# A change to a kernel

A Trainium2 kernel in Tile for eight cores. Each change is traced through the code before it is run; then its result is given, and at the end why.

## The inputs

From the reference program:

~~~python
D_MODEL = 1024
BATCH = 1
SEQ = 256
DEPTH = 2
HEAD_DIM = 64
N_MIXERS = 4
N_HEADS = D_MODEL // (N_MIXERS * HEAD_DIM)
W_A = N_HEADS * HEAD_DIM
W_B = N_HEADS * HEAD_DIM
W_C = N_HEADS * HEAD_DIM
W_D = N_HEADS * HEAD_DIM
D_MIX = W_A + W_B + W_C + W_D
IN_COLS = 3 * W_A + 2 * W_B + 3 * W_C + 3 * W_D
MOBA_BLOCK = 256
MOBA_TOPK = 3
MOBA_Q_CHUNK = 32
SGU_CHUNK = 128
CONV_WIDTH = 3
DILATED_PATTERNS = ((128, 1), (512, 4), (2048, 16))
D_FF = 2816
N_EXPERTS = 8
TOP_K = 2
MOE_BLOCK = 256
N_DENSE = (DEPTH + 1) // 2
N_MOE = DEPTH // 2
RMS_EPS = 1e-6
LN_EPS = 1e-5
ATTN_SCALE = HEAD_DIM ** -0.5
kernel_name = 'hybrid_moba_sgu_conv_dilated_moe_block'
_drawn_inputs = setup_float32
def setup_float32(seed: int = 0) -> dict:
    key = jax.random.key(0)
    ks = jax.random.split(key, 18)
    def nrm(k, shape, scale):
        return jax.random.normal(k, shape, jnp.float32) * scale
    return {
        'x': nrm(ks[0], (BATCH, SEQ, D_MODEL), 1.0),
        'g_mix': 1.0 + nrm(ks[1], (DEPTH, D_MODEL), 0.02),
        'w_in': nrm(ks[2], (DEPTH, D_MODEL, IN_COLS), D_MODEL ** -0.5),
        'sgu_ln_g': 1.0 + nrm(ks[3], (DEPTH, W_B), 0.02),
        'sgu_w': nrm(ks[4], (DEPTH, N_HEADS, SGU_CHUNK, SGU_CHUNK), SGU_CHUNK ** -0.5),
        'sgu_b': nrm(ks[5], (DEPTH, N_HEADS, SGU_CHUNK), 0.02),
        'conv_w': nrm(ks[6], (DEPTH, CONV_WIDTH, W_C), CONV_WIDTH ** -0.5),
        'w_out': nrm(ks[7], (DEPTH, D_MIX, D_MODEL), D_MIX ** -0.5),
        'g_ffn': 1.0 + nrm(ks[8], (DEPTH, D_MODEL), 0.02),
        'dense_w_gate': nrm(ks[9], (N_DENSE, D_MODEL, D_FF), D_MODEL ** -0.5),
        'dense_w_up': nrm(ks[10], (N_DENSE, D_MODEL, D_FF), D_MODEL ** -0.5),
        'dense_w_down': nrm(ks[11], (N_DENSE, D_FF, D_MODEL), D_FF ** -0.5),
        'router_w': nrm(ks[12], (N_MOE, D_MODEL, N_EXPERTS), D_MODEL ** -0.5),
        'moe_w_gate': nrm(ks[13], (N_MOE, N_EXPERTS, D_MODEL, D_FF), D_MODEL ** -0.5),
        'moe_w_up': nrm(ks[14], (N_MOE, N_EXPERTS, D_MODEL, D_FF), D_MODEL ** -0.5),
        'moe_w_down': nrm(ks[15], (N_MOE, N_EXPERTS, D_FF, D_MODEL), D_FF ** -0.5),
        'g_final': 1.0 + nrm(ks[16], (D_MODEL,), 0.02),
    }
def setup_float32(seed=0):
    import zlib
    import numpy as np
    out = dict(_drawn_inputs(seed))
    spreads = {}
    factors = {'sgu_ln_g': 3.694, 'sgu_b': 3.52, 'g_final': 2.862}
    for name, (base, spread) in spreads.items():
        noise = np.random.default_rng([zlib.crc32(name.encode()), seed]).standard_normal(out[name].shape)
        drawn = base * np.exp(spread * noise) if base else spread * noise
        out[name] = __import__('jax').numpy.asarray(drawn.astype(out[name].dtype))
    for name, factor in factors.items():
        out[name] = (out[name] * factor).astype(out[name].dtype)
    return out
def setup_inputs():
    return {k: jnp.asarray(v).astype(jnp.bfloat16) for k, v in setup_float32(0).items()}
~~~

## The kernel

This version passes the check below. Lines that stand in the diff are not repeated here, as marked.

~~~python
import numpy as np
import concourse.bass as bass
from concourse import mybir
BF = mybir.dt.bfloat16
F32 = mybir.dt.float32
I32 = mybir.dt.int32
ACTF = mybir.ActivationFunctionType
ALU = mybir.AluOpType
AX = mybir.AxisListType
ALL = ("core_a", "core_b", "hbm")
CAP = 96
NEG = -1.0e30
def input_shard_spec():
    return {
        "conv_w": (None, None, ALL),
        "sgu_ln_g": (None, ALL),
        "w_out": (None, None, ALL),
        "dense_w_gate": (None, None, ALL),
        "dense_w_up": (None, None, ALL),
        "dense_w_down": (None, None, ALL),
        "moe_w_gate": (None, ALL, None, None),
        "moe_w_up": (None, ALL, None, None),
        "moe_w_down": (None, ALL, None, None),
    }
def _tables():
    i = np.arange(256)[:, None]
    j = np.arange(256)[None, :]
    d = i - j
    causal = d >= 0
    cnt_d = (causal & (d <= 128)).astype(int) + (causal & (d % 4 == 0)) + (causal & (d % 16 == 0))
    per_core = np.zeros((8, 128, 384 + 8 + 1), np.float32)
    for c in range(8):
        cnt = causal.astype(int) if c < 4 else cnt_d
        b = np.where(cnt > 0, np.log(np.maximum(cnt, 1)), NEG).astype(np.float32)
# ... lines 35 to 55 stand in the diff
    with tc.sbuf_pool(name="sb", bufs=1) as sb, tc.psum_pool(name="ps", bufs=1) as ps, \
            tc.sbuf_pool(name="wk", bufs=1) as wk:
# ... lines 58 to 131 stand in the diff
        mgs = ins["moe_w_gate"][0, 0].rearrange("(t p) f -> p t f", p=128)
# ... lines 133 to 176 stand in the diff
        rxy = sb.tile([128, 2, 8, 256], BF, name="rxy", tag="m3")
        ry = [rxy[:, 0], recv_tile([128, 8, 256], BF, "ry1")[:]]
        rx = [rxy[:, 1], recv_tile([128, 8, 256], BF, "rx1")[:]]
        rss = [recv_tile([128, 8, 2], F32, f"rss{n}") for n in range(2)]
        ract = sb.tile([128, 3, 8, 256], BF, name="ract", tag="m0")
        rxt = recv_tile([128, 8, 2, 128], BF, "rxt")
        rlg = recv_tile([128, 8, 18], F32, "rlg")
        rfs = recv_tile([128, 8, 2], F32, "rfs")
        bufs = [*rst, rxy, ry[1], rx[1], *rss, ract, rxt, rlg, rfs]
        rmo, rfin = ry[1], rxt
        NS = 2 + 2 + 2 + 2 + 3 + 2 + 1 + 2
        with tc.collective(replica_groups=GROUP, shared_outs=[b[:] for b in bufs], sems=NS) as cc:
            sems = list(cc.sems)
            def gather(dst, src):
                s = sems.pop(0)
                inc = cc.remote_dma_broadcast_einops(dst, src, remote_sem=s, repeat="R p f -> S p R f")
                cc.wait_inc(s, inc, acquire=[dst])
            def rstd_from(ss, name):
                r = wk.tile([128, 2], F32, name=name)
                V.tensor_scalar(r[:], ss, 1e-6, None, ALU.add)
                G.tensor_tensor(r[:], r[:], negh[:], ALU.pow)
                return r
            def bcast(r, name):
                dg = wk.tile([128, 2, 128], F32, name="dg")
                pb = ps.tile([128, 256], F32, name="pb", tag="pb")
                for t in range(2):
                    V.tensor_scalar(dg[:, t, :], identf, r[:, t:t + 1], None, ALU.mult)
                    T.matmul(pb[:, t * 128:(t + 1) * 128], onesf, dg[:, t, :], start=True, stop=True)
                rb = wk.tile([128, 256], F32, name="rbc")
                S.copy(rb[:], pb[:])
                return rb
            def send_x(n, psum, resid_in, gcol, resid_out):
                rg = wk.tile([128, 256], F32, name="rg", tag="rg")
                V.tensor_scalar(rg[:], resid_in[:], gslf[:, gcol:gcol + 1], None, ALU.mult)
                xg = wk.tile([128, 256], BF, name="xg")
                V.scalar_tensor_tensor(xg[:], psum[:], gslf[:, gcol:gcol + 1], rg[:], ALU.mult, ALU.add)
                gather(rx[n], xg[:])
                V.tensor_tensor(resid_out[:], psum[:], resid_in[:], ALU.add)
                sq = wk.tile([128, 256], BF, name="sq")
                V.tensor_tensor(sq[:], resid_out[:], resid_out[:], ALU.mult)
                pss = ps.tile([128, 2], F32, name="pss", tag="pb")
                for t in range(2):
                    T.matmul(pss[:, t:t + 1], sq[:, t * 128:(t + 1) * 128], onesb[:, 0:1], start=True, stop=True)
                ss = wk.tile([128, 2], F32, name="ss")
                S.mul(ss[:], pss[:], 1.0 / 1024.0)
                gather(rss[n][:], ss[:])
            def recv_rstd(n):
                s = wk.tile([128, 2], F32, name="ssr")
# ... lines 225 to 231 stand in the diff
            xT0 = sb.tile([128, 8, 256], BF, name="xT0", tag="A")
            for k in range(8):
                px = ps.tile([128, 256], BF, name="px", tag=f"p{k % 2}")
# ... lines 235 to 273 stand in the diff
                T.matmul(psc[:, 128:384], qT[:, 128:256], kT[:, :], start=True, stop=True)
                sc = wk.tile([128, 384], F32, name="sc", tag="u4")
                nm = wk.tile([128, 2], F32, name="nm")
                pr = wk.tile([128, 384], BF, name="pr")
                zz = wk.tile([128, 2], F32, name="zz")
                dz = wk.tile([128, 2, 128], BF, name="dz")
                rz = wk.tile([128, 2], F32, name="rz")
                for t, (a, b) in enumerate([(0, 128), (128, 384)]):
                    V.tensor_tensor_reduce(sc[:, a:b], psc[:, a:b], bias[:, a:b], -1.0, 3.0e38, ALU.add, ALU.min,
                                           nm[:, t:t + 1])
                    S.activation(pr[:, a:b], sc[:, a:b], ACTF.Exp, scale=-1.0, bias=nm[:, t:t + 1],
                                 accum_out=zz[:, t:t + 1])
                    V.reciprocal(rz[:, t:t + 1], zz[:, t:t + 1])
                    V.tensor_scalar(dz[:, t, :], ident[:], rz[:, t:t + 1], None, ALU.mult)
                ppt = ps.tile([128, 384], F32, name="ppt", tag="p6")
                T.matmul(ppt[:, 0:128], pr[:, 0:128], dz[:, 0, :], start=True, stop=True)
                T.matmul(ppt[:, 128:256], pr[:, 128:256], dz[:, 1, :], start=True, stop=True)
                T.matmul(ppt[:, 256:384], pr[:, 256:384], dz[:, 1, :], start=True, stop=True)
                pT = wk.tile([128, 384], BF, name="pT")
                S.copy(pT[:], ppt[:])
                po = ps.tile([64, 256], F32, name="po", tag="p0")
# ... lines 295 to 319 stand in the diff
                for t in range(2):
                    V.tensor_scalar(vn[:, t, :], vB[:, t, :], mean[:, t:t + 1], var[:, t:t + 1], ALU.subtract, ALU.mult)
                psv = ps.tile([128, 256], F32, name="psv", tag="p1")
                for t in range(2):
# ... lines 324 to 339 stand in the diff
                m = 128 if j < 2 else 96
                pgu = ps.tile([128, 2, 256], F32, name="pgu", tag=f"p{3 + j}")
                for n, w in enumerate((wg, wu)):
                    for k in range(8):
                        lw = w[:, k, j:256:2] if j < 2 else w[:, k, 256:352]
                        T.matmul(pgu[0:m, n, :], lw, rx[0][:, k, :], start=k == 0, stop=k == 7)
                gs = wk.tile([128, 2, 256], F32, name="gs", tag="u1")
                V.tensor_tensor(gs[0:m], pgu[0:m], rb1[0:m].unsqueeze(1).broadcast_to([m, 2, 256]), ALU.mult)
                sl = wk.tile([128, 256], F32, name="sl", tag="u3", bufs=2)
                S.activation(sl[0:m], gs[0:m, 0, :], ACTF.Silu)
                at = wk.tile([128, 256], BF, name="at", bufs=2)
                V.tensor_tensor(at[0:m], sl[0:m], gs[0:m, 1, :], ALU.mult)
                gather(ract[0:m, j, :, :], at[0:m, :])
            px2 = ps.tile([128, 256], F32, name="px2", tag="p2")
            n = 0
            for j in range(3):
                m = 128 if j < 2 else 96
                for R in range(8):
# ... lines 358 to 371 stand in the diff
                    T.matmul(px3[:, t, :], ry[1][:, R, t * 128:(t + 1) * 128], wo[1][:, R, :], start=R == 0, stop=R == 7)
            px3T = ps.tile([128, 256], F32, name="px3T", tag="p3")
            for R in range(8):
                T.matmul(px3T[:], wo[1][:, R, :], ry[1][:, R, :], start=R == 0, stop=R == 7)
            x3 = sb.tile([128, 2, 128], F32, name="x3")
            V.tensor_tensor(x3[:], px3[:], res2t[:], ALU.add)
            xg3 = sb.tile([128, 2, 128], BF, name="xg3")
            gbc = gbf[:, 0, :].unsqueeze(1).broadcast_to([128, 2, 128])
            V.tensor_tensor(xg3[:], x3[:], gbc, ALU.mult)
            gather(rxt[:].rearrange("p R t c -> p R (t c)"), xg3[:].rearrange("p t c -> p (t c)"))
            lgs = wk.tile([128, 18], F32, name="lgs")
            jk3 = wk.tile([128, 128], F32, name="jk3")
            for t in range(2):
                S.activation(jk3[:], x3[:, t, :], ACTF.Square, scale=1.0 / 32.0, accum_out=lgs[:, 16 + t:17 + t])
            x3g = wk.tile([128, 256], F32, name="x3g", tag="rg")
            V.tensor_tensor(x3g[:], px3T[:], resid2[:], ALU.add)
            V.tensor_scalar(x3g[:], x3g[:], gslf[:, 3:4], None, ALU.mult)
            plg = ps.tile([128, 16], F32, name="plg", tag="pb")
            for t in range(2):
                T.matmul(plg[:, t * 8:(t + 1) * 8], x3g[:, t * 128:(t + 1) * 128], rtrf[:], start=True, stop=True)
            V.tensor_copy(lgs[:, 0:16], plg[:])
            gather(rlg[:], lgs[:])
            lsum = wk.tile([128, 18], F32, name="lsum")
            V.tensor_reduce(lsum[:], rlg[:].rearrange("p R t -> p t R"), axis=AX.X, op=ALU.add)
            rstd3 = rstd_from(lsum[:, 16:18], "rstd3")
            h3 = sb.tile([128, 8, 2, 128], BF, name="h3", tag="A")
            for t in range(2):
                S.activation(h3[:, :, t, :], rxt[:, :, t, :], ACTF.Copy, scale=rstd3[:, t:t + 1])
            lg = wk.tile([128, 2, 8], F32, name="lg")
            m8 = wk.tile([128, 2, 8], F32, name="m8")
            own = wk.tile([128, 2], F32, name="own")
            dd = wk.tile([128, 2, 2], F32, name="dd")
            sel = wk.tile([128, 2], F32, name="sel")
            selb = wk.tile([128, 2], BF, name="selb")
            jk8 = wk.tile([128, 8], F32, name="jk8")
            for t in range(2):
                V.tensor_scalar(lg[:, t, :], lsum[:, t * 8:(t + 1) * 8], rstd3[:, t:t + 1], None, ALU.mult)
                V.max(m8[:, t, :], lg[:, t, :])
                V.tensor_tensor_reduce(jk8[:], lg[:, t, :], emask, 1.0, 0.0, ALU.mult, ALU.add, own[:, t:t + 1])
                V.tensor_scalar(dd[:, t, 0:1], own[:, t:t + 1], m8[:, t, 0:1], None, ALU.subtract)
                V.tensor_scalar(dd[:, t, 1:2], m8[:, t, 1:2], m8[:, t, 0:1], None, ALU.subtract)
                V.tensor_scalar(sel[:, t:t + 1], own[:, t:t + 1], m8[:, t, 1:2], None, ALU.is_ge)
            V.tensor_copy(selb[:], sel[:])
            ee = wk.tile([128, 2, 2], F32, name="ee")
            S.activation(ee[:], dd[:], ACTF.Exp)
            gate = wk.tile([128, 2], F32, name="gate")
            V.tensor_scalar(gate[:], ee[:, :, 1], 1.0, None, ALU.add)
            V.reciprocal(gate[:], gate[:])
            V.tensor_tensor(gate[:], gate[:], ee[:, :, 0], ALU.mult)
            prk = ps.tile([128, 4], F32, name="prk", tag="pb")
            T.matmul(prk[:, 0:1], tri[:], selb[:, 0:1], start=True, stop=True)
            T.matmul(prk[:, 1:2], tri[:], selb[:, 1:2], start=True, stop=False)
            T.matmul(prk[:, 1:2], onesb[:], selb[:, 0:1], start=False, stop=True)
            T.matmul(prk[:, 2:3], onesb[:], selb[:, 0:1], start=True, stop=False)
            T.matmul(prk[:, 2:3], onesb[:], selb[:, 1:2], start=False, stop=True)
            rank = wk.tile([128, 2], F32, name="rank")
            V.tensor_copy(rank[:], prk[:, 0:2])
            cnt_i = wk.tile([128, 1], I32, name="cnt_i")
            V.tensor_copy(cnt_i[:], prk[:, 2:3])
            part = sb.tile([128, 8, 2, 128], BF, name="part", tag="B")
            def expert_pass(i):
                P = wk.tile([128, 2, CAP], BF, name="P")
                PG = wk.tile([128, 2, CAP], BF, name="PG")
                for t in range(2):
                    V.tensor_scalar(P[:, t, :], iot[:, i * CAP:(i + 1) * CAP], rank[:, t:t + 1], sel[:, t:t + 1],
                                    ALU.is_equal, ALU.mult)
                    V.tensor_scalar(PG[:, t, :], P[:, t, :], gate[:, t:t + 1], None, ALU.mult)
                hg = wk.tile([128, 8, CAP], BF, name="hg", tag="u4")
                for q in range(2):
                    ph = ps.tile([128, 4, CAP], F32, name="ph", tag=f"p{q}")
                    for k in range(4):
                        for t in range(2):
                            T.matmul(ph[:, k, :], h3[:, q * 4 + k, t, :], P[:, t, :], start=t == 0, stop=t == 1)
                    V.tensor_copy(hg[:, q * 4:q * 4 + 4, :], ph[:])
                pgt = ps.tile([CAP, 256], BF, name="pgt", tag="pb")
                for t in range(2):
                    T.transpose(pgt[:, t * 128:(t + 1) * 128], PG[:, t, :], ident[:])
                SC = wk.tile([CAP, 256], BF, name="SC")
                S.copy(SC[:], pgt[:])
                act = wk.tile([128, 22, CAP], BF, name="act", tag="u1")
                for fi, (a, b) in enumerate(FG):
                    nt = (b - a) // 128
                    pg = ps.tile([128, 4, CAP], F32, name="pg", tag=f"p{2 + 2 * (fi % 2)}")
                    pu = ps.tile([128, 4, CAP], F32, name="pu", tag=f"p{3 + 2 * (fi % 2)}")
                    for (pp, w) in ((pg, mg), (pu, mu)):
                        for j in range(nt):
                            for k in range(8):
                                T.matmul(pp[:, j, :], w[:, k, a + j * 128:a + (j + 1) * 128], hg[:, k, :],
                                         start=k == 0, stop=k == 7)
                    sg = wk.tile([128, 4, CAP], F32, name="sg", tag="u3", bufs=2)
                    S.activation(sg[:, 0:nt, :], pg[:, 0:nt, :], ACTF.Silu)
                    V.tensor_tensor(act[:, a // 128:b // 128, :], sg[:, 0:nt, :], pu[:, 0:nt, :], ALU.mult)
                for h in range(2):
                    py = ps.tile([CAP, 512], F32, name="py", tag="p6")
                    for f in range(22):
                        T.matmul(py[:], act[:, f, :], md[f][:, h * 512:(h + 1) * 512], start=f == 0, stop=f == 21)
                    yv = wk.tile([CAP, 512], BF, name="yv", bufs=2)
                    V.tensor_copy(yv[:], py[:])
                    for t in range(2):
                        pp = ps.tile([128, 4, 128], F32, name="pp", tag=f"p{t}")
                        T.matmul(pp[:].rearrange("p a b -> p (a b)"), SC[:, t * 128:(t + 1) * 128], yv[:], start=True, stop=True)
                        if i == 0:
# ... lines 474 to 486 stand in the diff
            cnt = nc.values_load(cnt_i[0:1, 0:1], min_val=0, max_val=256) if hasattr(nc, "values_load") else None
            if cnt is not None:
                with tc.If(cnt > CAP):
                    expert_pass(1)
                    with tc.If(cnt > 2 * CAP):
                        expert_pass(2)
            s = sems.pop(0)
            inc = cc.remote_dma_broadcast_einops(rmo, part[:].rearrange("p S t c -> p S (t c)"), remote_sem=s,
                                                 rearrange="R p S f -> S p R f")
            cc.wait_inc(s, inc, acquire=[rmo])
            pm = ps.tile([128, 256], F32, name="pm", tag="p2")
            for R in range(8):
                T.matmul(pm[:], ident[:], rmo[:, R, :], start=R == 0, stop=R == 7)
            x4 = sb.tile([128, 2, 128], F32, name="x4")
            V.tensor_tensor(x4[:].rearrange("p t c -> p (t c)"), pm[:], x3[:].rearrange("p t c -> p (t c)"), ALU.add)
            x4g = sb.tile([128, 2, 128], BF, name="x4g")
            V.tensor_tensor(x4g[:], x4[:], gbf[:, 1, :].unsqueeze(1).broadcast_to([128, 2, 128]), ALU.mult)
            gather(rfin[:].rearrange("p R t c -> p R (t c)"), x4g[:].rearrange("p t c -> p (t c)"))
            fs = wk.tile([128, 2], F32, name="fs")
            for t in range(2):
                S.activation(jk3[:], x4[:, t, :], ACTF.Square, scale=1.0 / 32.0, accum_out=fs[:, t:t + 1])
            gather(rfs[:], fs[:])
            fsum = wk.tile([128, 2], F32, name="fsum")
            V.tensor_reduce(fsum[:], rfs[:].rearrange("p R t -> p t R"), axis=AX.X, op=ALU.add)
            rf = rstd_from(fsum[:], "rf")
            ot = sb.tile([128, 2, 8, 128], BF, name="ot", tag="A")
            V.tensor_scalar(ot[:, 0], rfin[:, :, 0, :], rf[:, 0:1], None, ALU.mult)
            S.activation(ot[:, 1], rfin[:, :, 1, :], ACTF.Copy, scale=rf[:, 1:2])
            od = outs[0][0].rearrange("(t p) (R c) -> p t R c", p=128, c=128)
            Y.dma_start(out=od[:, 0], in_=ot[:, 0])
            S.dma_start(out=od[:, 1], in_=ot[:, 1])
~~~

## The check

Each version is built for the chip and then run in the instruction-level simulator with its race detector on. The run must end, and the outputs must be finite and agree with the reference within bounds. A version can fail by a data race, a semaphore race, a deadlock, NaN or inf, wrong values, a read of memory that it has not written, or a refusal by the build. The simulator fills memory that was never written with NaN and refuses most reads of bytes that still belong to an earlier tile. Tile gives a tile its slot at its first write; tiles of one tag take their slots in the order in which the code first writes them, while other ready work may be reordered; a deadlock over slots is found when the kernel is built. The race detector takes semaphore waits and drains, with what follows from them, as order. Queue order serves between TensorE's matmuls and transposes, except in the row-tile case below; on another engine it does not order a compute instruction's write after an earlier compute instruction's read, whatever the distance. It also counts as data races, when nothing orders them, two engines on one PSUM bank and 32-partition quadrant, reads included; two matmuls from different row tiles of one tiling mode into one bank and quadrant; and two Pool instructions in which different Q7 cores both read or both write the same 16 partitions, the cores being counted from each operand's start partition. A wait on an engine's compute instruction covers its earlier compute instructions. Most reads of SBUF or PSUM bytes last written under another tensor's name are refused, padding included.

## Change 1, to the kernel above

~~~diff
--- before.py
+++ after.py
@@ -35,21 +35,13 @@
         per_core[c, :, 0:128] = b[0:128, 0:128]
         per_core[c, :, 128:384] = b[128:256, :]
         per_core[c, :, 384 + c] = 1.0
-    com = np.zeros((128, 4, 128), np.float32)
-    p = np.arange(128)[:, None]
-    f = np.arange(128)[None, :]
-    com[:, 0, :] = p == f
-    com[:, 1, :] = p < f
-    com[:, 2, :] = 1.0
-    com[:, 3, :] = p <= f
-    return per_core, com
+    return per_core
 def kernel(tc, ins, outs):
     nc = tc.nc
     V, S, G, T, Y = nc.vector, nc.scalar, nc.gpsimd, nc.tensor, nc.sync
     GROUP = [list(range(8))]
-    per_core_np, com_np = _tables()
+    per_core_np = _tables()
     t_core = nc.inline_tensor(per_core_np, name="tab_core")
-    t_com = nc.inline_tensor(com_np, name="tab_com")
     SYNC = mybir.DependencyInfo(mybir.DependencyClass.Sync, mybir.DependencyReason.DATA)
     def after(dma, inst):
         tc.add_manual_dep(dma.ins, inst.ins.name, SYNC, reason="pace")
@@ -58,74 +50,66 @@
         pid = Y.partition_id()
         x_tok = sb.tile([128, 2, 1024], BF, name="x_tok", tag="B")
         Y.dma_start(out=x_tok[:], in_=ins["x"][0].rearrange("(t p) d -> p t d", p=128))
-        com = sb.tile([128, 4, 128], F32, name="com")
-        S.dma_start(out=com[:], in_=t_com[:])
-        gm, gf = [], []
-        gall = sb.tile([128, 4, 8], BF, name="gall")
-        for n, (nm, l) in enumerate([("g_mix", 0), ("g_ffn", 0), ("g_mix", 1), ("g_ffn", 1)]):
-            S.dma_start(out=gall[:, n, :], in_=ins[nm][l].rearrange("(t p) -> p t", p=128),
-                        allow_slow_non_contiguous=True)
+        gr = sb.tile([32, 128], BF, name="gr")
+        S.dma_start(out=gr[0:16, :], in_=ins["g_mix"][:].rearrange("l (t p) -> (l t) p", p=128))
+        S.dma_start(out=gr[16:32, :], in_=ins["g_ffn"][:].rearrange("l (t p) -> (l t) p", p=128))
         wi = [sb.tile([128, 8, 352], BF, name=f"wi{l}", tag=f"m{5 + l}") for l in range(2)]
         def load_wi(l):
             w = ins["w_in"][l].rearrange("(t p) d -> p t d", p=128)
             hb = pid * 64 + (pid // 4) * 1792
-            r = []
+            for t in range(0, 8, 4):
+                Y.dma_start(out=wi[l][:, t:t + 4, 192:224], in_=w[:, t:t + 4, bass.ds(pid * 32 + 1024, 32)])
+            for n in (2, 0, 1):
+                Y.dma_start(out=wi[l][:, :, n * 64:(n + 1) * 64], in_=w[:, :, bass.ds(hb + n * 256, 64)])
+            Y.dma_start(out=wi[l][:, :, 224:256], in_=w[:, :, bass.ds(pid * 32 + 768, 32)])
             for n in range(3):
-                r.append(Y.dma_start(out=wi[l][:, :, n * 64:(n + 1) * 64], in_=w[:, :, bass.ds(hb + n * 256, 64)]))
-            r.append(Y.dma_start(out=wi[l][:, :, 192:224], in_=w[:, :, bass.ds(pid * 32 + 1024, 32)]))
-            r.append(Y.dma_start(out=wi[l][:, :, 224:256], in_=w[:, :, bass.ds(pid * 32 + 768, 32)]))
-            for n in range(3):
-                r.append(Y.dma_start(out=wi[l][:, :, 256 + 32 * n:288 + 32 * n],
-                                     in_=w[:, :, bass.ds(pid * 32 + 1280 + 256 * n, 32)]))
-            return r
+                Y.dma_start(out=wi[l][:, :, 256 + 32 * n:288 + 32 * n],
+                            in_=w[:, :, bass.ds(pid * 32 + 1280 + 256 * n, 32)])
         load_wi(0)
+        gpid = G.partition_id()
         core = sb.tile([128, 393], F32, name="core")
         Y.dma_start(out=core[:], in_=t_core[bass.ds(pid, 1)].rearrange("o p f -> p (o f)"))
         bias = core[:, 0:384]
         emask = core[:, 384:392]
-        wsg, bsg, cw, lng = [], [], [], []
+        wsg2 = sb.tile([128, 2, 128], BF, name="wsg2")
+        bsg2 = sb.tile([128, 2, 128], BF, name="bsg2")
+        cw2 = sb.tile([128, 2, 4], BF, name="cw2")
         for l in range(2):
-            t1 = sb.tile([128, 128], BF, name=f"wsg{l}")
-            Y.dma_start(out=t1[:], in_=ins["sgu_w"][l, bass.ds(pid // 2, 1)].rearrange("o p f -> p (o f)"))
-            wsg.append(t1)
-            t2 = sb.tile([128, 128], BF, name=f"bsg{l}")
-            Y.dma_start(out=t2[64:96, :], in_=ins["sgu_b"][l, bass.ds(pid // 2, 1), :].broadcast_to([32, 128]))
-            bsg.append(t2)
-            t3 = sb.tile([128, 4], BF, name=f"cw{l}")
-            Y.dma_start(out=t3[96:128, 0:3], in_=ins["conv_w"][l].rearrange("k c -> c k"),
+            G.dma_start(out=wsg2[:, l, :], in_=ins["sgu_w"][l, bass.ds(gpid // 2, 1)].rearrange("o p f -> p (o f)"))
+            G.dma_start(out=bsg2[64:96, l, :], in_=ins["sgu_b"][l, bass.ds(gpid // 2, 1), :].broadcast_to([32, 128]))
+        for l in range(2):
+            G.dma_start(out=cw2[96:128, l, 0:3], in_=ins["conv_w"][l].rearrange("k c -> c k"),
                         allow_slow_non_contiguous=True)
-            Y.dma_start(out=t3[64:96, 3:4], in_=ins["sgu_ln_g"][l].unsqueeze(1))
-            cw.append(t3)
+        G.dma_start(out=cw2[64:96, :, 3], in_=ins["sgu_ln_g"][:].rearrange("l c -> c l"), allow_slow_non_contiguous=True)
         wo = [sb.tile([128, 8, 128], BF, name=f"wo{l}") for l in range(2)]
         def load_wo(l):
             w = ins["w_out"][l]
-            r = [Y.dma_start(out=wo[l][0:64, 0:4, :], in_=w[0:256].rearrange("(r p) c -> p r c", p=64)),
-                 Y.dma_start(out=wo[l][0:64, 4:8, :], in_=w[768:1024].rearrange("(r p) c -> p r c", p=64)),
-                 Y.dma_start(out=wo[l][64:96, :, :], in_=w[256:512].rearrange("(r p) c -> p r c", p=32)),
-                 Y.dma_start(out=wo[l][96:128, :, :], in_=w[512:768].rearrange("(r p) c -> p r c", p=32))]
-            return r
-        load_wo(0)
+            Y.dma_start(out=wo[l][0:64, 0:4, :], in_=w[0:256].rearrange("(r p) c -> p r c", p=64))
+            Y.dma_start(out=wo[l][0:64, 4:8, :], in_=w[768:1024].rearrange("(r p) c -> p r c", p=64))
+            Y.dma_start(out=wo[l][64:96, :, :], in_=w[256:512].rearrange("(r p) c -> p r c", p=32))
+            Y.dma_start(out=wo[l][96:128, :, :], in_=w[512:768].rearrange("(r p) c -> p r c", p=32))
         xs_tok = sb.tile([128, 2, 128], BF, name="xs_tok")
         Y.dma_start(out=xs_tok[:], in_=ins["x"][0].rearrange("(t p) d -> p t d", p=128)[:, :, bass.ds(pid * 128, 128)])
+        load_wo(0)
         wgu = sb.tile([128, 2, 8, 352], BF, name="wgu", tag="m1")
         wg, wu = wgu[:, 0], wgu[:, 1]
-        Y.dma_start(out=wg, in_=ins["dense_w_gate"][0].rearrange("(t p) d -> p t d", p=128))
-        Y.dma_start(out=wu, in_=ins["dense_w_up"][0].rearrange("(t p) d -> p t d", p=128))
+        for w_, nm in ((wg, "dense_w_gate"), (wu, "dense_w_up")):
+            for k in range(0, 8, 2):
+                Y.dma_start(out=w_[:, k:k + 2, :], in_=ins[nm][0].rearrange("(t p) d -> p t d", p=128)[:, k:k + 2, :])
         wd = sb.tile([128, 8, 3, 128], BF, name="wd", tag="m2")
         dwn = ins["dense_w_down"][0].rearrange("(R q) c -> R q c", R=8)
-        Y.dma_start(out=wd[:, :, 0:2, :].rearrange("p R j c -> p R (j c)"),
-                    in_=dwn[:, 0:256, :].rearrange("R (p j) c -> p R (j c)", j=2))
-        Y.dma_start(out=wd[0:96, :, 2, :], in_=dwn[:, 256:352, :].rearrange("R p c -> p R c"))
-        gsl = sb.tile([128, 4], BF, name="gsl")
-        for n, (nm, l) in enumerate([("g_mix", 0), ("g_ffn", 0), ("g_mix", 1), ("g_ffn", 1)]):
-            Y.dma_start(out=gsl[:, n:n + 1], in_=ins[nm][l, bass.ds(pid * 128, 128)].unsqueeze(1))
-        gb = sb.tile([128, 2, 128], BF, name="gb")
-        Y.dma_start(out=gb[:, 0, :], in_=ins["g_ffn"][1:2, bass.ds(pid * 128, 128)].broadcast_to([128, 128]))
-        Y.dma_start(out=gb[:, 1, :], in_=ins["g_final"][bass.ds(pid * 128, 128)].unsqueeze(0).broadcast_to([128, 128]))
-        rtr = sb.tile([128, 8], BF, name="rtr")
-        Y.dma_start(out=rtr[:], in_=ins["router_w"][0, bass.ds(pid * 128, 128), :])
+        for R in range(0, 8, 4):
+            Y.dma_start(out=wd[:, R:R + 4, 0:2, :].rearrange("p R j c -> p R (j c)"),
+                        in_=dwn[R:R + 4, 0:256, :].rearrange("R (p j) c -> p R (j c)", j=2))
+        for R in range(0, 8, 4):
+            Y.dma_start(out=wd[0:96, R:R + 4, 2, :], in_=dwn[R:R + 4, 256:352, :].rearrange("R p c -> p R c"))
         load_wi(1)
         load_wo(1)
+        gb = sb.tile([128, 2, 128], BF, name="gb")
+        G.dma_start(out=gb[:, 0, :], in_=ins["g_ffn"][1:2, bass.ds(gpid * 128, 128)].broadcast_to([128, 128]))
+        G.dma_start(out=gb[:, 1, :], in_=ins["g_final"][bass.ds(gpid * 128, 128)].unsqueeze(0).broadcast_to([128, 128]))
+        rtr = sb.tile([128, 8], BF, name="rtr")
+        G.dma_start(out=rtr[:], in_=ins["router_w"][0, bass.ds(gpid * 128, 128), :])
         mg = sb.tile([128, 8, 2816], BF, name="mg")
         mu = sb.tile([128, 8, 2816], BF, name="mu")
         MD = [(0, 2, "m5"), (2, 6, "m3"), (6, 9, "m2"), (9, 14, "m1"), (14, 20, "m0"), (20, 22, "m6")]
@@ -133,44 +117,58 @@
         mus = ins["moe_w_up"][0, 0].rearrange("(t p) f -> p t f", p=128)
         mds = ins["moe_w_down"][0, 0].rearrange("(i p) c -> p i c", p=128)
         FG = [(0, 512), (512, 1024), (1024, 1536), (1536, 2048), (2048, 2560), (2560, 2816)]
+        for a in range(0, 2816, 704):
+            for k in range(8):
+                Y.dma_start(out=mg[:, k, a:a + 704], in_=mgs[:, k, a:a + 704])
+                Y.dma_start(out=mu[:, k, a:a + 704], in_=mus[:, k, a:a + 704])
+        onesb = sb.tile([128, 128], BF, name="onesb")
+        V.memset(onesb[:], 1.0)
+        onesf_t = sb.tile([128, 128], F32, name="onesf")
+        V.memset(onesf_t[:], 1.0)
+        onesf = onesf_t[:]
         ident = sb.tile([128, 128], BF, name="ident")
-        V.tensor_copy(ident[:], com[:, 0, :])
-        identf = com[:, 0, :]
+        G.affine_select(out=ident[:], in_=onesb[:], pattern=[[-1, 128]], compare_op=ALU.is_equal, fill=0.0, base=0, channel_multiplier=1)
+        identf_t = sb.tile([128, 128], F32, name="identf")
+        G.affine_select(out=identf_t[:], in_=onesf, pattern=[[-1, 128]], compare_op=ALU.is_equal, fill=0.0, base=0, channel_multiplier=1)
+        identf = identf_t[:]
         tri = sb.tile([128, 128], BF, name="tri")
-        V.tensor_copy(tri[:], com[:, 1, :])
-        onesb = sb.tile([128, 128], BF, name="onesb")
-        V.tensor_copy(onesb[:], com[:, 2, :])
-        onesf = com[:, 2, :]
-        triu = com[:, 3, :]
-        gallf = sb.tile([128, 4, 8], F32, name="gallf")
-        V.tensor_copy(gallf[:], gall[:])
-        gslf = sb.tile([128, 4], F32, name="gslf")
-        G.tensor_copy(gslf[:], gsl[:])
-        gbf = sb.tile([128, 2, 128], F32, name="gbf")
-        G.tensor_copy(gbf[:], gb[:])
-        rtrf = sb.tile([128, 8], F32, name="rtrf")
-        G.tensor_copy(rtrf[:], rtr[:])
+        G.affine_select(out=tri[:], in_=onesb[:], pattern=[[1, 128]], compare_op=ALU.is_gt, fill=0.0, base=0, channel_multiplier=-1)
+        triu_t = sb.tile([128, 128], F32, name="triu")
+        G.affine_select(out=triu_t[:], in_=onesf, pattern=[[1, 128]], compare_op=ALU.is_ge, fill=0.0, base=0, channel_multiplier=-1)
+        triu = triu_t[:]
         negh = sb.tile([128, 2], F32, name="negh")
         G.memset(negh[:], -0.5)
         iot = sb.tile([128, 3 * CAP], F32, name="iot")
         G.iota(iot[:], [[1, 3 * CAP]], base=0, channel_multiplier=0, allow_small_or_imprecise_dtypes=True)
-        cwf, wT = [], []
-        for l in range(2):
-            c = sb.tile([128, 4], F32, name=f"cwf{l}")
-            G.tensor_copy(c[96:128, 0:3], cw[l][96:128, 0:3])
-            G.tensor_copy(c[64:96, 3:4], cw[l][64:96, 3:4])
-            cwf.append(c)
+        gallf = sb.tile([128, 4, 8], F32, name="gallf")
+        pgr = ps.tile([128, 32], BF, name="pgr", tag="pb")
+        T.transpose(pgr[:], gr[:], ident[0:32, 0:32])
+        V.tensor_copy(gallf[:].rearrange("p a b -> p (a b)"), pgr[:])
+        gidx = {"m0": 0, "m1": 1, "f0": 2, "f1": 3}
         resid = sb.tile([128, 256], F32, name="resid0")
-        for l in range(2):
-            pt = ps.tile([128, 128], BF, name="ptr", tag="p0")
-            T.transpose(pt[:], wsg[l][:], ident[:])
-            w = sb.tile([128, 128], BF, name=f"wT{l}")
-            V.tensor_tensor(w[:], pt[:], triu, ALU.mult)
-            wT.append(w)
-        pt = ps.tile([128, 256], BF, name="ptr2", tag="p0")
-        for t in range(2):
-            T.transpose(pt[:, t * 128:(t + 1) * 128], xs_tok[:, t, :], ident[:])
-        V.tensor_copy(resid[:], pt[:])
+        gslf = sb.tile([128, 4], F32, name="gslf")
+        gbf = sb.tile([128, 2, 128], F32, name="gbf")
+        rtrf = sb.tile([128, 8], F32, name="rtrf")
+        cwf2 = sb.tile([128, 2, 4], F32, name="cwf2")
+        bsf2 = sb.tile([128, 2, 128], F32, name="bsf2")
+        wT = [sb.tile([128, 128], BF, name=f"wT{l}") for l in range(2)]
+        def late_constants():
+            gm = wk.tile([128, 4, 8], F32, name="gm")
+            V.tensor_tensor(gm[:], gallf[:], emask.unsqueeze(1).broadcast_to([128, 4, 8]), ALU.mult)
+            V.tensor_reduce(gslf[:], gm[:], axis=AX.X, op=ALU.add)
+            G.tensor_copy(cwf2[96:128, :, 0:3], cw2[96:128, :, 0:3])
+            G.tensor_scalar(cwf2[64:96, :, 3], cw2[64:96, :, 3], 0.25, None, ALU.mult)
+            G.tensor_scalar(bsf2[64:96], bsg2[64:96], 0.5, None, ALU.mult)
+            for l in range(2):
+                pt = ps.tile([128, 128], BF, name="ptr", tag="p0")
+                T.transpose(pt[:], wsg2[:, l, :], ident[:])
+                V.tensor_tensor(wT[l][:], pt[:], triu, ALU.mult)
+            pt = ps.tile([128, 256], BF, name="ptr2", tag="p1")
+            for t in range(2):
+                T.transpose(pt[:, t * 128:(t + 1) * 128], xs_tok[:, t, :], ident[:])
+            S.copy(resid[:], pt[:])
+            G.tensor_copy(gbf[:], gb[:])
+            G.tensor_copy(rtrf[:], rtr[:])
         def recv_tile(shape, dt, name):
             return sb.tile(shape, dt, name=name)
         rst = [recv_tile([128, 8, 4], F32, f"rst{l}") for l in range(2)]
@@ -225,7 +223,7 @@
                 V.tensor_reduce(s[:], rss[n][:].rearrange("p R t -> p t R"), axis=AX.X, op=ALU.add)
                 return rstd_from(s[:], "rstd")
             ss0 = wk.tile([128, 2], F32, name="ss0")
-            junk = sb.tile([128, 1024], BF, name="junk")
+            junk = sb.tile([128, 1024], BF, name="junk", tag="m0")
             for t in range(2):
                 S.activation(junk[:], x_tok[:, t, :], ACTF.Square, scale=1.0 / 32.0, accum_out=ss0[:, t:t + 1])
             rstd0 = rstd_from(ss0[:], "rstd")
@@ -235,39 +233,49 @@
                 for t in range(2):
                     T.transpose(px[:, t * 128:(t + 1) * 128], x_tok[:, t, k * 128:(k + 1) * 128], ident[:])
                 V.tensor_scalar(xT0[:, k, :], px[:], gallf[:, 0, k:k + 1], None, ALU.mult)
-            def mixer(l, xT, rstd):
+            late_constants()
+            def mixer(l, xT, rstd, rb):
                 W = wi[l]
-                rb = bcast(rstd, f"rb{l}")
+                ptk = ps.tile([128, 2, 96], F32, name="ptk", tag="p3")
+                for t in range(2):
+                    for k in range(8):
+                        T.matmul(ptk[:, t, :], xT[:, k, t * 128:(t + 1) * 128], W[:, k, 128:224], start=k == 0, stop=k == 7)
                 pqk = ps.tile([128, 256], F32, name="pqk", tag="p2")
                 for k in range(8):
                     T.matmul(pqk[:], W[:, k, 0:128], xT[:, k, :], start=k == 0, stop=k == 7)
-                ptk = ps.tile([128, 2, 96], F32, name="ptk", tag="p3")
-                for t in range(2):
-                    for k in range(8):
-                        T.matmul(ptk[:, t, :], xT[:, k, t * 128:(t + 1) * 128], W[:, k, 128:224], start=k == 0, stop=k == 7)
                 pz2 = ps.tile([128, 256], F32, name="pz2", tag="p4")
                 for k in range(8):
                     T.matmul(pz2[:], W[:, k, 224:352], xT[:, k, :], start=k == 0, stop=k == 7)
+                def gelu2(out, z, p0, p1, shape, tag, accum=None):
+                    w1 = wk.tile([128] + shape, F32, name="gl" + tag)
+                    w_ = w1[p0:p1]
+                    V.tensor_tensor(w_, z, z, ALU.mult)
+                    V.tensor_scalar(w_, w_, 0.044715, 1.0, ALU.mult, ALU.add)
+                    V.tensor_tensor(w_, w_, z, ALU.mult)
+                    S.activation(w_, w_, ACTF.Tanh, scale=0.7978845608028654)
+                    if accum is None:
+                        V.scalar_tensor_tensor(out, w_, 1.0, z, ALU.add, ALU.mult)
+                    else:
+                        for t in range(2):
+                            V.scalar_tensor_tensor(out[:, t, :], w_[:, t, :], 1.0, z[:, t, :], ALU.add, ALU.mult,
+                                                   accum_out=accum[:, t:t + 1])
+                zv = wk.tile([128, 2, 32], F32, name="zv")
+                vB = wk.tile([128, 2, 32], F32, name="vB")
+                st = wk.tile([128, 4], F32, name="st")
+                vA = wk.tile([128, 2, 64], BF, name="vA")
+                jk = wk.tile([128, 32], F32, name="jk")
+                for t in range(2):
+                    V.tensor_scalar(zv[:, t, :], ptk[:, t, 64:96], rstd[:, t:t + 1], None, ALU.mult)
+                gelu2(vB[:], zv[:], 0, 128, [2, 32], "v", st)
+                for t in range(2):
+                    V.tensor_tensor_reduce(jk[:], vB[:, t, :], vB[:, t, :], 1.0, 0.0, ALU.mult, ALU.add, st[:, 2 + t:3 + t])
+                gather(rst[l][:], st[:])
+                for t in range(2):
+                    S.activation(vA[:, t, :], ptk[:, t, 0:64], ACTF.Copy, scale=rstd[:, t:t + 1])
                 qT = wk.tile([64, 256], BF, name="qT")
                 kT = wk.tile([64, 256], BF, name="kT")
                 V.scalar_tensor_tensor(qT[:], pqk[0:64, :], 0.125, rb[0:64, :], ALU.mult, ALU.mult)
                 V.tensor_tensor(kT[:], pqk[64:128, :], rb[64:128, :], ALU.mult)
-                vB = wk.tile([128, 2, 32], F32, name="vB")
-                st = wk.tile([128, 4], F32, name="st")
-                vA = wk.tile([128, 2, 64], BF, name="vA")
-                jk = wk.tile([128, 32], F32, name="jk")
-                for t in range(2):
-                    S.activation(vB[:, t, :], ptk[:, t, 64:96], ACTF.Gelu_apprx_tanh, scale=rstd[:, t:t + 1],
-                                 accum_out=st[:, t:t + 1])
-                for t in range(2):
-                    V.tensor_tensor_reduce(jk[:], vB[:, t, :], vB[:, t, :], 1.0, 0.0, ALU.mult, ALU.add, st[:, 2 + t:3 + t])
-                gather(rst[l][:], st[:])
-                z2 = wk.tile([128, 256], F32, name="z2")
-                V.tensor_tensor(z2[:], pz2[:], rb[:], ALU.mult)
-                gu = wk.tile([128, 256], F32, name="gu")
-                S.activation(gu[64:96, :], z2[0:32, :], ACTF.Gelu_apprx_tanh)
-                for t in range(2):
-                    S.activation(vA[:, t, :], ptk[:, t, 0:64], ACTF.Copy, scale=rstd[:, t:t + 1])
                 yT = wk.tile([128, 256], BF, name="yT")
                 psc = ps.tile([128, 384], F32, name="psc", tag="p5")
                 T.matmul(psc[:, 0:128], qT[:, 0:128], kT[:, 0:128], start=True, stop=True)
@@ -295,25 +303,29 @@
                 T.matmul(po[:, 0:128], vA[:, 0, :], pT[:, 0:128], start=True, stop=True)
                 T.matmul(po[:, 128:256], vA[:, 0, :], pT[:, 128:256], start=True, stop=False)
                 T.matmul(po[:, 128:256], vA[:, 1, :], pT[:, 256:384], start=False, stop=True)
-                V.tensor_copy(yT[0:64, :], po[:])
+                z2 = wk.tile([128, 256], F32, name="z2")
+                V.tensor_tensor(z2[:], pz2[:], rb[:], ALU.mult)
+                gu = wk.tile([128, 256], F32, name="gu")
+                gelu2(gu[64:96, :], z2[0:32, :], 0, 32, [256], "u")
                 zc = wk.tile([128, 258], F32, name="zc")
                 G.memset(zc[96:128, 0:2], 0.0)
                 V.tensor_tensor(zc[96:128, 2:258], z2[64:96, :], z2[96:128, :], ALU.mult)
                 y1 = wk.tile([128, 256], F32, name="y1")
                 y2 = wk.tile([128, 256], F32, name="y2", tag="y2")
-                cv = cwf[l]
+                cv = cwf2[:, l]
                 G.tensor_scalar(y1[96:128, :], zc[96:128, 2:258], cv[96:128, 2:3], None, ALU.mult)
                 V.scalar_tensor_tensor(y2[96:128, :], zc[96:128, 1:257], cv[96:128, 1:2], y1[96:128, :], ALU.mult, ALU.add)
                 V.scalar_tensor_tensor(y1[96:128, :], zc[96:128, 0:256], cv[96:128, 0:1], y2[96:128, :], ALU.mult, ALU.add)
                 V.tensor_tensor(yT[96:128, :], y1[96:128, :], z2[32:64, :], ALU.mult)
+                S.copy(yT[0:64, :], po[:])
                 sm = wk.tile([128, 4], F32, name="sm")
                 V.tensor_reduce(sm[:], rst[l][:].rearrange("p R t -> p t R"), axis=AX.X, op=ALU.add)
                 mean = wk.tile([128, 2], F32, name="mean")
                 V.tensor_scalar(mean[:], sm[:, 0:2], 1.0 / 256.0, None, ALU.mult)
                 msq = wk.tile([128, 2], F32, name="msq")
-                V.tensor_tensor(msq[:], mean[:], mean[:], ALU.mult)
+                V.scalar_tensor_tensor(msq[:], mean[:], 0.25, mean[:], ALU.mult, ALU.mult)
                 var = wk.tile([128, 2], F32, name="var")
-                V.scalar_tensor_tensor(var[:], sm[:, 2:4], 1.0 / 256.0, msq[:], ALU.mult, ALU.subtract)
+                V.scalar_tensor_tensor(var[:], sm[:, 2:4], 0.25 / 256.0, msq[:], ALU.mult, ALU.subtract)
                 V.tensor_scalar(var[:], var[:], 1e-5, None, ALU.add)
                 G.tensor_tensor(var[:], var[:], negh[:], ALU.pow)
                 vn = wk.tile([128, 2, 32], BF, name="vn")
@@ -324,16 +336,16 @@
                     T.matmul(psv[64:96, t * 128:(t + 1) * 128], vn[:, t, :], wT[l][:], start=True, stop=True)
                 sv = wk.tile([128, 2, 128], F32, name="sv", tag="y2")
                 V.scalar_tensor_tensor(sv[64:96], psv[64:96, :].rearrange("p (t c) -> p t c", t=2), cv[64:96, 3:4],
-                                       bsg[l][64:96, :].unsqueeze(1).broadcast_to([32, 2, 128]), ALU.mult, ALU.add)
+                                       bsf2[64:96, l].unsqueeze(1).broadcast_to([32, 2, 128]), ALU.mult, ALU.add)
                 V.tensor_tensor(yT[64:96, :], sv[64:96].rearrange("p t c -> p (t c)"), gu[64:96, :], ALU.mult)
                 gather(ry[l], yT[:])
-                return yT
-            mixer(0, xT0, rstd0)
+            rb0 = bcast(rstd0, 'rb0')
+            mixer(0, xT0, rstd0, rb0)
             px1 = ps.tile([128, 256], F32, name="px1", tag="p2")
             for R in range(8):
                 T.matmul(px1[:], wo[0][:, R, :], ry[0][:, R, :], start=R == 0, stop=R == 7)
             resid1 = sb.tile([128, 256], F32, name="resid1")
-            send_x(0, px1, resid, 1, resid1)
+            send_x(0, px1, resid, 2, resid1)
             rstd1 = recv_rstd(0)
             rb1 = bcast(rstd1, "rb1")
             for j in range(3):
@@ -358,14 +370,15 @@
                     T.matmul(px2[:], wd[0:m, R, j, :], ract[0:m, j, R, :], start=n == 0, stop=n == 23)
                     n += 1
             resid2 = sb.tile([128, 256], F32, name="resid2")
-            send_x(1, px2, resid1, 2, resid2)
+            send_x(1, px2, resid1, 1, resid2)
             res2t = sb.tile([128, 2, 128], F32, name="res2t")
             prt = ps.tile([128, 256], F32, name="prt", tag="p3")
             for t in range(2):
                 T.transpose(prt[:, t * 128:(t + 1) * 128], resid2[:, t * 128:(t + 1) * 128], identf)
             V.tensor_copy(res2t[:].rearrange("p t c -> p (t c)"), prt[:])
             rstd2 = recv_rstd(1)
-            mixer(1, rx[1], rstd2)
+            rb2 = bcast(rstd2, 'rb2')
+            mixer(1, rx[1], rstd2, rb2)
             px3 = ps.tile([128, 2, 128], F32, name="px3", tag="p2")
             for t in range(2):
                 for R in range(8):
@@ -474,13 +487,11 @@
                             V.tensor_copy(part[:, h * 4:h * 4 + 4, t, :], pp[:])
                         else:
                             V.tensor_tensor(part[:, h * 4:h * 4 + 4, t, :], part[:, h * 4:h * 4 + 4, t, :], pp[:], ALU.add)
-            for (a, b) in FG:
-                Y.dma_start(out=mg[:, :, a:b], in_=mgs[:, :, a:b])
-                Y.dma_start(out=mu[:, :, a:b], in_=mus[:, :, a:b])
             md = {}
             for (a, b, tg) in MD:
                 t_ = sb.tile([128, b - a, 1024], BF, name=f"md{a}", tag=tg)
-                Y.dma_start(out=t_[:], in_=mds[:, a:b, :])
+                for f in range(a, b):
+                    Y.dma_start(out=t_[:, f - a, :], in_=mds[:, f, :])
                 for f in range(a, b):
                     md[f] = t_[:, f - a, :]
             expert_pass(0)
~~~

### Trace

1. Hunks, in order.
- Tables: `com` and its inline tensor go; `_tables()` returns `per_core`.
- Loads: `gr` [32,128] replaces `gall`; `load_wi` is reordered; `wsg2`, `bsg2`, `cw2`, `gb`, `rtr` move to the Pool queue with `gpid`; wide loads are split; `mg`/`mu` load early.
- Constants: `affine_select` builds `ident`, `identf`, `tri`, `triu`; `gallf` comes from a transpose in tag pb; `late_constants` uses p0 and p1.
- `junk` takes tag m0, shared with `ract` and `md14`.
- Mixer: `ptk` first, `gelu2` replaces the Gelu activation, `rb` is passed in, factors 0.25 and 0.5 appear.
- `send_x` columns become 2 and 1; `md` loads go per f.

2. Gain columns. `gr` rows 0-7 hold g_mix[0], 8-15 g_mix[1], 16-23 g_ffn[0], 24-31 g_ffn[1]. The transpose `T.transpose(pgr[:], gr[:], ident[0:32, 0:32])` gives [128,32], so `gallf[:, a, t]` has a = 0, 1, 2, 3 in that order. `gslf` is the sum of `gallf` times the one-hot `emask`, so column a is this core's slice. Mixer 0 uses `gallf[:, 0, k:k+1]`; `send_x(0, ..., 2, ...)` takes g_ffn[0]; `send_x(1, ..., 1, ...)` takes g_mix[1]; `gslf[:, 3:4]` still takes g_ffn[1]. The renumbering is consistent.

3. Masks. With value base + multiplier·p + step·f: `ident` keeps p − f = 0; `tri` keeps f − p > 0, the old p < f; `triu` keeps f − p ≥ 0, the old p <= f. Corners: p=0,f=0 gives `tri` 0 and `triu` 1; p=127,f=127 the same. All operands are SBUF, which Pool may touch.

4. Do the doubled GELUs cancel? `gelu2` forms z², then 0.044715·z²+1, times z, tanh of 0.79788 times that, then (w+1)·z = 2·gelu. So `vB` = 2v. `mean` = 2m; `msq` = 0.25·2m·2m = m²; `var` = (0.25/256)·4Σv² − m², the true variance. `vn` = 2 times true. `psv`·(0.25g) is half, plus 0.5·bias is half; times `gu` = 2·gelu gives the true product. `accum_out=accum[:, t:t + 1]` sums `vB` per t, as the old activation did. Values agree.

5. Partitions in `gelu2`. For "u", `w1[0:32]` and `z2[0:32, :]` both start at quadrant 0, and the output goes to `gu[64:96]`. For "v" everything is [128,2,32], and `zv` is written by both trips t = 0, 1 before use. `z2` is wholly written before `gelu2` reads it. Closed.

6. Small constants. `cw2[96:128, l, 0:3]` is written for l = 0 and 1; `cw2[64:96, :, 3]` by [32,2]. The Pool ops read exactly those. `cv = cwf2[:, l]` is read at [96:128, 0:3] and [64:96, 3:4] only. `bsf2[64:96, l]` is [32,128], unsqueezed to [32,2,128]. No unwritten element is read. Can two Pool ops touch the same bytes from different Q7 cores? The partial ops on `cwf2` and `bsf2` have no full-width Pool partner on those bytes, but other Pool ops, such as the `affine_select` calls, are full-width over the same 16-partition groups; `gbf` and `rtrf` are full on both sides. Closed for the bytes; on the shared partitions it is likely that Tile orders the Pool ops.

7. Split loads. `mg`: a = 0, 704, 1408, 2112, each 704 wide, ends at 2816; k 0..7 covers all. `wd`: R 0 and 4, columns 0:2 on 128 rows and column 2 on 96. `wgu`: k 0, 2, 4, 6. `wi`: 192:224 in two halves, 0:192, 224:256, 256:352. `md`: t_ slices 0..b−a−1. All bytes that are read are covered.

8. PSUM. `pgr` shares pb with `pb`, `pss`, `plg`, `prk`, `pgt`; its reader is one copy. `ptr` twice on p0 and `ptr2` on p1 follow the last `px` uses (k=6 on p0, k=7 on p1) in code order. In `ptk`, the t=0 group ends before the t=1 `start` clears the bank's bits, so its finished sum stays. `po` on p0 now has its copy later (`S.copy(yT[0:64, :], po[:])`), and nothing else takes p0 before it. Closed.

9. Space, bytes per partition at 32-byte rounding. sb: 109568 through `wT`, with `mg` and `mu` at 90112. The m tags: 5632+5632+8192+6144+11264+12288 = 49152. Receive tiles 13312, tag A 4096, residual and x tiles 6144. Sum 182272. wk: 4288 for broadcast and send, 2208 for gelu and v, 1536 for q/k/y, 3680 for scores, 5152 for z2..y2, 256, 8320 for u1/u3/at, 1120 for routing, 3328 for expert, 192 rest: 30080. Total 212352 against about 212,800. It fits by about 450; with `junk` on its own 2048 bytes it would not.

10. `junk` in m0. Could it wait for `ract` for ever? m0 has one slot. In code order the first write of `junk` (the Square activation) comes before `gather(ract[0:m, j, :, :], ...)`, and `junk` has no reader, so its release depends only on two activations. `ract` then gets the slot, and `md14` after the `px2` matmuls. A cycle would arise only if opening the collective with `ract` in `shared_outs` counted as its first write. The printed lines show no write there, and how the opening treats the slot is not visible. This remains the open risk.

11. Could a peer's data land in `ract` while `junk` is being written? A peer sends `at` only after `rx[0]`, `rss[0]` and `ry[0]` have arrived, and those need this core's `st`, which needs `rstd0`, which needs `ss0` from both `junk` activations. The chain runs through completion waits, so the writes are ordered.

12. Moved waits. No explicit wait is removed; `cc.wait_inc` stays in `gather`, and the gather count is unchanged: rst, ry twice each, x and ss twice each, three `ract`, rxt, rlg, one `s`, rfin, rfs = 16 = NS. The `md` loads wait on Y for earlier tag owners, none of which depends on a later Y load.

13. Weighing. Values, coverage, banks, semaphores and space close. The riskiest new access is the `junk` write in m0; its line order ahead of the first `gather(ract...)` closes it under slot-at-first-write. If the collective's opening claims `ract` instead, the build would report a deadlock. The forecast is a pass, with deadlock as the main alternative.

Verdict before the run: it passes the check (chance of passing: 66 in 100).

### Result

The version deadlocked.

~~~text
concourse.bass_interp.DeadlockException: Deadlock detected!
Tile junk_284 (needed by I-285, InstActivation from kernel.py::228) is waiting for a slot of tag 'm0' of pool 'sb' (bufs=1); all of that tag's slots are held by ract_276.
Tile zc_746 (needed by I-747, InstMemset from kernel.py::311) is waiting for a slot of tag 'zc' (without tag= or offset=, a tile's tag is its name) of pool 'wk' (bufs=1); all of that tag's slots are held by zc_445.
Tile md2_870 (needed by I-871, InstDMACopy from kernel.py::494) is waiting for a slot of tag 'm3' of pool 'sb' (bufs=1); all of that tag's slots are held by rxy_271.
Tile md6_875 (needed by I-876, InstDMACopy from kernel.py::494) is waiting for a slot of tag 'm2' of pool 'sb' (bufs=1); all of that tag's slots are held by wd_152.
Tile md9_879 (needed by I-880, InstDMACopy from kernel.py::494) is waiting for a slot of tag 'm1' of pool 'sb' (bufs=1); all of that tag's slots are held by wgu_143.
Tile md20_892 (needed by I-893, InstDMACopy from kernel.py::494) is waiting for a slot of tag 'm6' of pool 'sb' (bufs=1); all of that tag's slots are held by wi1_111.
If the tiles on a line above must be live at the same time, raise bufs= for their tag or give some of them another tag.
Core 0, ins I-286, InstActivation from kernel.py::228 deadlocked waiting for instruction I-285, InstActivation from kernel.py::228 to complete in instruction I-286
Core 0, ins I-288, InstTensorScalarPtr from kernel.py::194 deadlocked waiting for instruction I-285, InstActivation from kernel.py::228 to complete in instruction I-288
Core 0, ins I-288, InstTensorScalarPtr from kernel.py::194 deadlocked waiting for instruction I-286, InstActivation from kernel.py::228 to complete in instruction I-288
Core 0, ins I-289, InstTensorTensor from kernel.py::195 deadlocked waiting for instruction I-288, InstTensorScalarPtr from kernel.py::194 to complete in instruction I-289
[cut]
~~~

## Trying a fix

Step 10 named this risk: `ract_276`, listed in `shared_outs`, already holds m0 when `junk_284` asks for it in I-285. `junk` needs a slot free at that point; tag u1 of `wk` is next used by `gs`, and holds 4224 bytes for `act`.

~~~diff
--- before.py
+++ after.py
@@ -224,5 +224,5 @@
                 return rstd_from(s[:], "rstd")
             ss0 = wk.tile([128, 2], F32, name="ss0")
-            junk = sb.tile([128, 1024], BF, name="junk", tag="m0")
+            junk = wk.tile([128, 1024], BF, name="junk", tag="u1")
             for t in range(2):
                 S.activation(junk[:], x_tok[:, t, :], ACTF.Square, scale=1.0 / 32.0, accum_out=ss0[:, t:t + 1])
~~~

`junk` takes u1 first, is released after the two Square activations, and `gs` follows it much later, so no cycle remains. Its 2048 bytes fit in the 4224 of u1, and the space total stays as it was. The other slot lines should go with the blocked activation. A race or wrong value behind the deadlock could still show in the new constants or `gelu2`, but the trace closes those; a pass is expected. Chance of passing: 85 in 100.

The patched version passed the check.

The check passes, so moving `junk` off `m0` removes the deadlock, and the new constants and `gelu2` pass in the same run; the patched version was not run on a chip. The patch cures the fault. It keeps the shared space and gives up nothing visible, since `gs` depends on the two activations through data anyway. Tag `A` would be another place, untried: `xT0` would then wait for `junk`.

## Why change 1 failed

What decides the case is that a collective's shared outputs hold their slots from its opening. The message shows that `ract_276` already holds `m0` when `junk_284` asks for it. That it took the slot at the opening follows from the printed code: `tc.collective(..., shared_outs=[b[:] for b in bufs], sems=NS)` stands above `junk`, and no other line before `junk` claims `ract`.

The data closes the cycle: `ract` is released only after the `px2` matmuls, which need the gathers that descend from `rstd0` and so from `ss0`.

In the kernel before the change `junk` had no tag and so owned a slot.

On a chip. The build stops while the instructions are being ordered, so no program exists and nothing reaches a chip.

The trace in hindsight. Step 10 named the condition for the cycle and left it open, but it also said that `junk` comes first and "`ract` then gets the slot". Step 13 closed the risk with "its line order ahead of the first `gather(ract...)` closes it under slot-at-first-write". That took the local `gather` line for the first claim on `ract`.

The printed code spoke against this. `ract` is listed in `shared_outs`, and peers' broadcasts write its bytes, which suggests that it needs an address when the collective opens. With one slot in `m0`, the order of the opening and the activation was the whole question.

Recounted, the sum in step 9 holds: 182272 + 30080 = 212352, about 450 below about 212,800, and 2048 more bytes for a separate `junk` would not fit. The patched version keeps that total, because `u1` already has 4224 bytes. Step 12's 16 sends, 15 calls of `gather` and the one direct broadcast into `rmo`, match `NS`. Step 11's ordering argument could not matter in the failing version, which deadlocks first; in the patched version `junk` is no longer in the bytes of `ract`, so the question falls away.

To carry over. When a scratch tile is put on the tag of a collective's shared output with `bufs=1`, and nothing writes that output before the opening, treat the opening of the collective as the moment that output takes the slot. A scratch tile first written before the opening is safe if its last use needs nothing after the opening. One first written after it waits for the shared output's last use, so it is safe only if nothing up to that use needs it, as with `md14`. Otherwise raise `bufs` where the space allows, or give the scratch tile a tag whose holders do not need it for their own release; the tag's slot, grown if need be, must still fit in the space.
